# Finer interleaving of the HGRN gate projection with the decay levels, wider level matmuls, and an earlier value projection in even Strassen blocks

A Trainium2 kernel in Tile, reviewed for correctness before it was run.

## The reference

~~~python
import math
import jax, jax.numpy as jnp
from jax import lax
import numpy as np
D_MODEL = 1024
BATCH = 1
SEQ = 2048
DEPTH = 1
DEC_BATCH = 8
DEC_SEQ = 4
PAST_LEN = 8192
PAGE_SIZE = 128
HG_HEADS = 4
HG_DK = 128
HG_DV = 128
HG_FWIDTH = HG_HEADS * HG_DK
HG_WIDTH = HG_HEADS * HG_DV
HG_CHUNK = 64
N_Q = 8
N_KV = 2
HEAD_DIM = 64
GROUP = N_Q // N_KV
WINDOW = 128
ROT_DIM = HEAD_DIM // 4
ROPE_THETA = 500000.0
SWA_WIDTH = N_Q * HEAD_DIM
D_FF = 4 * D_MODEL
EPS = 1e-6
NEG_INF = -1e30
IN_SPLITS = (HG_FWIDTH, HG_FWIDTH, HG_WIDTH, HG_WIDTH, SWA_WIDTH, N_KV * HEAD_DIM, N_KV * HEAD_DIM, D_MODEL, D_MODEL)
D_IN = sum(IN_SPLITS)
kernel_name = "hgrn2_swa_sink_gated_hybrid_step"
def _rmsnorm(x, w):
    xf = x.astype(jnp.float32)
    y = xf * lax.rsqrt(jnp.mean(xf * xf, axis=-1, keepdims=True) + EPS)
    return (y * w.astype(jnp.float32)).astype(x.dtype)
def _rotary(x, pos):
    half = ROT_DIM // 2
    inv = jnp.exp(-math.log(ROPE_THETA) * jnp.arange(half, dtype=jnp.float32) * (2.0 / ROT_DIM))
    ang = pos.astype(jnp.float32)[:, None] * inv[None, :]
    cos = jnp.cos(ang)[:, None, :].astype(x.dtype)
    sin = jnp.sin(ang)[:, None, :].astype(x.dtype)
    x1 = x[..., :half]
    x2 = x[..., half:ROT_DIM]
    return jnp.concatenate([x1 * cos - x2 * sin, x2 * cos + x1 * sin, x[..., ROT_DIM:]], axis=-1)
def _hgrn_recurrence(q, logf, k, v, s0, chunk):
    B, H, T, _ = q.shape
    n = T // chunk
    def blocks(t):
        return t.reshape(B, H, n, chunk, t.shape[-1]).transpose(2, 0, 1, 3, 4)
    causal = jnp.tril(jnp.ones((chunk, chunk), dtype=bool))[:, :, None]
    def step(S, inp):
        qc, lc, kc, vc = inp
        b = jnp.cumsum(lc, axis=-2)
        o_inter = jnp.einsum('bhcd,bhde->bhce', qc * jnp.exp(b), S)
        diff = b[..., :, None, :] - b[..., None, :, :]
        decay = jnp.exp(jnp.where(causal, diff, -jnp.inf))
        attn = jnp.einsum('bhtd,bhtsd,bhsd->bhts', qc, decay, kc)
        o_intra = jnp.einsum('bhts,bhse->bhte', attn, vc)
        bl = b[..., -1:, :]
        S_new = jnp.exp(bl[..., 0, :])[..., None] * S + jnp.einsum('bhsd,bhse->bhde', kc * jnp.exp(bl - b), vc)
        return S_new, o_inter + o_intra
    S, o = lax.scan(step, s0.astype(jnp.float32), (blocks(q), blocks(logf), blocks(k), blocks(v)))
    o = o.transpose(1, 2, 0, 3, 4).reshape(B, H, T, v.shape[-1])
    return o, S
def _sink_attention(q, k, v, mask, sinks):
    s = jnp.einsum('...qhgd,...khd->...hgqk', q.astype(jnp.float32), k.astype(jnp.float32)) * (HEAD_DIM ** -0.5)
    s = jnp.where(mask, s, NEG_INF)
    sink = jnp.broadcast_to(sinks.astype(jnp.float32).reshape(N_KV, GROUP, 1, 1), s.shape[:-1] + (1,))
    p = jax.nn.softmax(jnp.concatenate([s, sink], axis=-1), axis=-1)[..., :-1]
    return jnp.einsum('...hgqk,...khd->...qhgd', p.astype(v.dtype), v)
def _swa_prompt(q, k, v, sinks):
    B, T = q.shape[:2]
    nb = T // WINDOW
    qb = q.reshape(B, nb, WINDOW, N_KV, GROUP, HEAD_DIM)
    kb = k.reshape(B, nb, WINDOW, N_KV, HEAD_DIM)
    vb = v.reshape(B, nb, WINDOW, N_KV, HEAD_DIM)
    padw = ((0, 0), (1, 0), (0, 0), (0, 0), (0, 0))
    k2 = jnp.concatenate([jnp.pad(kb, padw)[:, :-1], kb], axis=2)
    v2 = jnp.concatenate([jnp.pad(vb, padw)[:, :-1], vb], axis=2)
    i = jnp.arange(WINDOW)[:, None]
    j = jnp.arange(2 * WINDOW)[None, :]
    rel = i + WINDOW - j
    kpos = (jnp.arange(nb)[:, None, None] - 1) * WINDOW + j[None]
    mask = (rel >= 0)[None] & (rel < WINDOW)[None] & (kpos >= 0)
    o = _sink_attention(qb, k2, v2, mask[:, None, None], sinks)
    return o.reshape(B, T, SWA_WIDTH)
def _swa_sample(q, k, v, ck, cv, sinks):
    Bd, Tn = q.shape[:2]
    wb = ck.shape[1]
    kall = jnp.concatenate([ck, k], axis=1)
    vall = jnp.concatenate([cv, v], axis=1)
    qpos = PAST_LEN + jnp.arange(Tn)
    kpos = PAST_LEN - wb + jnp.arange(wb + Tn)
    rel = qpos[:, None] - kpos[None, :]
    mask = (rel >= 0) & (rel < WINDOW)
    o = _sink_attention(q.reshape(Bd, Tn, N_KV, GROUP, HEAD_DIM), kall, vall, mask, sinks)
    return o.reshape(Bd, Tn, SWA_WIDTH), kall[:, -wb:], vall[:, -wb:]
def _layer(x, pos, ck, cv, s0, w_in, lb, hg_norm_w, sinks, w_up_a, w_up_b, w_o, n1, n2, w_ff1, w_ff2):
    B, T, _ = x.shape
    h = _rmsnorm(x, n1)
    z = h @ w_in
    hq, hf, hi, hg, sq, sk, sv, ga, gb = jnp.split(z, np.cumsum(IN_SPLITS)[:-1], axis=-1)
    f = lb + (1.0 - lb) * jax.nn.sigmoid(hf.astype(jnp.float32))
    def heads(t, d):
        return t.reshape(B, T, HG_HEADS, d).transpose(0, 2, 1, 3)
    o_hg, s_new = _hgrn_recurrence(heads(hq.astype(jnp.float32), HG_DK), heads(jnp.log(f), HG_DK),
                                   heads(1.0 - f, HG_DK), heads(hi.astype(jnp.float32), HG_DV),
                                   s0, math.gcd(T, HG_CHUNK))
    o_hg = _rmsnorm(o_hg.transpose(0, 2, 1, 3), hg_norm_w)
    y_a = (o_hg.reshape(B, T, HG_WIDTH).astype(x.dtype) * jax.nn.silu(hg)) @ w_up_a
    q = _rotary(sq.reshape(B, T, N_Q, HEAD_DIM), pos)
    k = _rotary(sk.reshape(B, T, N_KV, HEAD_DIM), pos)
    v = sv.reshape(B, T, N_KV, HEAD_DIM)
    if ck is None:
        o_b = _swa_prompt(q, k, v, sinks)
        nk, nv = k[:, -WINDOW:], v[:, -WINDOW:]
    else:
        o_b, nk, nv = _swa_sample(q, k, v, ck, cv, sinks)
    y_b = o_b @ w_up_b
    m = jax.nn.sigmoid(ga) * y_a + jax.nn.sigmoid(gb) * y_b
    x = x + m @ w_o
    h2 = _rmsnorm(x, n2)
    x = x + jnp.square(jax.nn.relu(h2 @ w_ff1)) @ w_ff2
    return x, nk, nv, s_new.astype(x.dtype)
def setup_inputs(seed: int = 0) -> dict:
    key = jax.random.key(seed)
    ks = jax.random.split(key, 18)
    f32 = jnp.float32
    wb = min(WINDOW, PAST_LEN)
    nrm = lambda k, s, sc: jax.random.normal(k, s, f32) * sc
    return {
        "x_prompt": nrm(ks[0], (BATCH, SEQ, D_MODEL), 1.0),
        "x_sample": nrm(ks[1], (DEC_BATCH, DEC_SEQ, D_MODEL), 1.0),
        "cache_swa_k": nrm(ks[2], (DEPTH, DEC_BATCH, wb, N_KV, HEAD_DIM), 1.0),
        "cache_swa_v": nrm(ks[3], (DEPTH, DEC_BATCH, wb, N_KV, HEAD_DIM), 1.0),
        "state_hgrn": nrm(ks[4], (DEPTH, DEC_BATCH, HG_HEADS, HG_DK, HG_DV), 0.3),
        "w_in": nrm(ks[5], (DEPTH, D_MODEL, D_IN), D_MODEL ** -0.5),
        "hgrn_lb_logits": nrm(ks[6], (DEPTH + 1, HG_FWIDTH), 0.5),
        "hgrn_norm_w": 1.0 + nrm(ks[7], (DEPTH, HG_HEADS, HG_DV), 0.02),
        "sinks": nrm(ks[8], (DEPTH, N_Q), 1.0),
        "w_up_a": nrm(ks[9], (DEPTH, HG_WIDTH, D_MODEL), HG_WIDTH ** -0.5),
        "w_up_b": nrm(ks[10], (DEPTH, SWA_WIDTH, D_MODEL), SWA_WIDTH ** -0.5),
        "w_o": nrm(ks[11], (DEPTH, D_MODEL, D_MODEL), D_MODEL ** -0.5),
        "norm1_w": 1.0 + nrm(ks[12], (DEPTH, D_MODEL), 0.02),
        "norm2_w": 1.0 + nrm(ks[13], (DEPTH, D_MODEL), 0.02),
        "w_ff1": nrm(ks[14], (DEPTH, D_MODEL, D_FF), D_MODEL ** -0.5),
        "w_ff2": nrm(ks[15], (DEPTH, D_FF, D_MODEL), D_FF ** -0.5),
        "normf_w": 1.0 + nrm(ks[16], (D_MODEL,), 0.02),
    }
def reference(x_prompt, x_sample, cache_swa_k, cache_swa_v, state_hgrn, w_in, hgrn_lb_logits, hgrn_norm_w,
              sinks, w_up_a, w_up_b, w_o, norm1_w, norm2_w, w_ff1, w_ff2, normf_w):
    lb_all = jnp.cumsum(jax.nn.softmax(hgrn_lb_logits.astype(jnp.float32), axis=0), axis=0)
    bp, tp = x_prompt.shape[:2]
    pos_p = jnp.arange(tp)
    pos_s = PAST_LEN + jnp.arange(x_sample.shape[1])
    xp, xs = x_prompt, x_sample
    kp_l, vp_l, sp_l, ks_l, vs_l, ss_l = [], [], [], [], [], []
    for l in range(DEPTH):
        wl = (w_in[l], lb_all[l], hgrn_norm_w[l], sinks[l], w_up_a[l], w_up_b[l], w_o[l],
              norm1_w[l], norm2_w[l], w_ff1[l], w_ff2[l])
        s0 = jnp.zeros((bp, HG_HEADS, HG_DK, HG_DV), jnp.float32)
        xp, kp, vp, sp = _layer(xp, pos_p, None, None, s0, *wl)
        xs, ksn, vsn, ssn = _layer(xs, pos_s, cache_swa_k[l], cache_swa_v[l], state_hgrn[l], *wl)
        kp_l.append(kp); vp_l.append(vp); sp_l.append(sp)
        ks_l.append(ksn); vs_l.append(vsn); ss_l.append(ssn)
    y_prompt = _rmsnorm(xp, normf_w)
    y_sample = _rmsnorm(xs, normf_w)
    return (y_prompt, y_sample, jnp.stack(kp_l), jnp.stack(vp_l), jnp.stack(sp_l),
            jnp.stack(ks_l), jnp.stack(vs_l), jnp.stack(ss_l))
_drawn_inputs = setup_inputs
def setup_inputs(seed=0):
    import zlib
    import numpy as np
    out = dict(_drawn_inputs(seed))
    spreads = {}
    factors = {'hgrn_norm_w': 21.727,
     'sinks': 200.0,
     'norm2_w': 8.612,
     'normf_w': 23.457,
     'w_up_b': 5.098}
    for name, (base, spread) in spreads.items():
        noise = np.random.default_rng([zlib.crc32(name.encode()), seed]).standard_normal(out[name].shape)
        drawn = base * np.exp(spread * noise) if base else spread * noise
        out[name] = __import__('jax').numpy.asarray(drawn.astype(out[name].dtype))
    for name, factor in factors.items():
        out[name] = (out[name] * factor).astype(out[name].dtype)
    return out
~~~

## The kernel before

This version passed the check below.

Parts that the change does not touch are left out, as marked.

~~~python
from contextlib import ExitStack
import concourse.bass as bass
import concourse.tile as tile
from concourse import mybir
from concourse._compat import with_exitstack
F32 = mybir.dt.float32
F32R = mybir.dt.float32r
BF16 = mybir.dt.bfloat16
U8 = mybir.dt.uint8
AF = mybir.ActivationFunctionType
ALU = mybir.AluOpType
AX = mybir.AxisListType
PSUM = bass.MemoryType.PSUM
P = 128
D = 1024
KD = D // P
HH = 4
NQ = 8
NKV = 2
HD = 64
G = NQ // NKV
SW = NQ * HD
W = 128
DFF = 4 * D
EPS = 1e-6
NEG = -1e30
DB = 8
DS = 4
NS = DB * DS
BT = 512
GC = 256
C_HQ, C_HF, C_HI, C_HG, C_SQ, C_GA, C_GB = 0, 512, 1024, 1536, 2048, 2816, 3840
LEVELS = (1, 2, 4, 8, 16, 32, 64)
# ... lines 34 to 42 left out
):
    nc = tc.nc
    SEQ = xT.shape[1] - NS
# ... lines 46 to 49 left out
    TM = bt + NS
    NTM = ncb + 1
    nsb = nblk // 2
    OPW = 8 * TM
    cp = ctx.enter_context(tc.tile_pool(name="cp", bufs=1))
    big = ctx.enter_context(tc.tile_pool(name="big", bufs=1))
    cm_ctx = ExitStack()
    wp = ctx.enter_context(tc.tile_pool(name="wp", bufs=1))
    pp = ctx.enter_context(tc.tile_pool(name="pp", bufs=1, space=PSUM))
    cm = cm_ctx.enter_context(tc.tile_pool(name="cm", bufs=1, reuse_waits="tile"))
    def op(slot, dt, name):
        return big.tile([P, OPW], dt, tag=f"o{slot}", name=name)
    def wtile(dt, name):
        return wp.tile([P, 1024], dt, tag="w", bufs=12, name=name)
    def psum(tag, bufs, name):
        return pp.tile([P, 512], F32, tag=tag, bufs=bufs, name=name)
    def mm_ps(name):
        return psum("mm", 2, name)
    def tp_ps(name):
# ... lines 69 to 74 left out
    def t4(name, dt=F32):
        return wk.tile([P, 1024], dt, tag="t4", bufs=3, name=name)
    def t2(name):
        return wk.tile([P, 512], F32, tag="t2", bufs=3, name=name)
    def small(name, n, bufs=4):
        return wk.tile([P, n], F32, tag=f"s{n}", bufs=bufs, name=name)
    cols = cp.tile([P, c_cols.shape[1]], F32, name="cols")
    nc.gpsimd.dma_start(cols, c_cols)
    n1c, n2c, l0, l1, nfc = cols[:, 0:8], cols[:, 8:16], cols[:, 16:20], cols[:, 20:24], cols[:, 28:36]
    ident = cp.tile([P, P], F32, name="ident")
    nc.gpsimd.dma_start(ident, c_id)
    negh = cp.tile([P, 1], F32, name="negh")
    nc.gpsimd.memset(negh, -0.5)
    neg = cm.tile([P, 1], F32, name="neg")
    nc.gpsimd.memset(neg, NEG)
    cf = cm.tile([P, c_f32.shape[1]], F32, name="cf")
# ... lines 91 to 95 left out
    cu = cm.tile([P, c_msk.shape[1]], U8, name="cu")
# ... lines 97 to 102 left out
    rot = cm.tile([P, SEQ // P + 1, 32], F32, name="rot")
    nc.gpsimd.dma_start(rot, c_rot.rearrange("p (c r) -> p c r", r=32))
    st = cm.tile([P, HH, P], F32, name="state")
    v_last = cm.tile([P, P], F32, name="v_last")
    k_last = cm.tile([P, P], F32, name="k_last")
# ... lines 108 to 114 left out
    def split_w(raw, name):
        wh, wl = wtile(F32R, "h_" + name), wtile(F32R, "l_" + name)
        split_out(wh, wl, raw)
        return wh, wl
    def split_in(hi, lo):
        nc.scalar.copy(hi, F(lo))
        nc.vector.tensor_tensor(lo, F(lo), F(hi), ALU.subtract)
    def unit_rows(w, k0, a, c0, nc_, name):
        src = w[k0 * P:(k0 + a) * P, c0:c0 + nc_].rearrange("(k p) c -> p k c", p=P)
        return unit([(0, P, src)], a, name)
    def gemm_T(ps, n, wts, acts, t0):
        nk = len(wts)
        for k in range(nk):
# ... lines 128 to 163 left out
    def sum_sq(dst, src, n, junk=None):
        if junk is None:
            junk = wk.tile([P, 1024], BF16, tag="junk", bufs=1, name="junk")
        nc.scalar.activation(junk[0:src.shape[0], 0:n], src, AF.Square, accum_out=dst)
    WT = {256: 128, 512: 128, 264: 88, 528: 88, 544: 68}
    def stat(rs, sq, n, name, ring=tp_ps):
        w = WT[n]
        nt = n // w
# ... lines 172 to 177 left out
        nc.gpsimd.tensor_tensor(rs, rs, negh[0:w].broadcast_to([w, nt]), ALU.pow)
    def spread(dst, rs, n, name, ring=tp_ps):
        w = WT[n]
        for t0, ln in chunks_of(n):
# ... lines 182 to 205 left out
    def split_out(dh, dl, src):
        nc.scalar.copy(dh, src)
        nc.vector.tensor_tensor(dl, src, F(dh), ALU.subtract)
    def prod(ps, wv, av, k0, t0, n, first, last=True):
        for k in range(4):
            wh, wl = wv[:, 0, k, k0:k0 + P], wv[:, 1, k, k0:k0 + P]
# ... lines 212 to 249 left out
    class Unit:
# ... lines 251 to 254 left out
        def st(u, name):
            return u.st_(u.ln, f"{name}_{u.N}")
        def mm(u, ps, wn, an, first):
            prod(ps, u.w[wn], u.A[an], 0, u.t0, u.ln, first, True)
        def snap(u, name):
# ... lines 260 to 264 left out
            return x
        def a(u, chain=True):
            pB = (u.ring if chain else sw_ps)("fB_" + u.N)[:, 0:u.ln]
            u.mm(pB, "B11", "A11", True)
# ... lines 269 to 331 left out
    def geometry(bi):
        smp = bi == nblk - 1
        ns = NS if smp else 0
        T = bt + ns
# ... lines 336 to 343 left out
    def start_T(bi):
        T = geometry(bi)[2]
# ... lines 346 to 352 left out
    NZ = HH + 2 * KD
# ... lines 354 to 357 left out
    def lo_(v):
        return F(v)[:, 1]
    def kmaj(x, r0, nk, c0, n):
        return x[r0 * P:(r0 + nk) * P, c0:c0 + n].rearrange("(k p) t -> p k t", p=P)
    hT_next = [opT(0, g, "hT") for g in range(2)]
    wk_ctx = ExitStack()
    wk = wk_ctx.enter_context(tc.tile_pool(name="wk0", bufs=1, reuse_waits="tile"))
    na_bufs = 2
    def wk_tmp(tag, name):
        if tag == "ns":
            return small(name, 8)
        return wk.tile([P, TM], F32, tag=tag, bufs=(na_bufs if tag == "na" else 1), name=name) if tag == "na" or na_bufs == 3 else t2(name)
# ... lines 370 to 378 left out
    rs0 = cm.tile([P, 2, ncb], F32, name="rs0")
    rb0 = wk_tmp("na", "rb_first")[:, 0:bt]
    def first_split(i):
        for k in (2 * i, 2 * i + 1):
            hi, lo = (hT_next[k // 4][:, s, k % 4] for s in range(2))
            nc.scalar.activation(hi, x0[:, k], AF.Copy, scale=n1c[:, k:k + 1])
            nc.vector.scalar_tensor_tensor(lo, x0[:, k], n1c[:, k:k + 1], F(hi), ALU.mult, ALU.subtract)
    def first_stat(i, wl):
        if i < KD // 2 - 1:
            return
# ... lines 389 to 396 left out
    lbw = cm.tile([P, 6, HH], F32, name="lbw")
# ... lines 398 to 407 left out
    hn5 = cm.tile([P, HH], F32, name="hn5")
    nc.vector.tensor_scalar(hn5, cols[:, 24:28], 0.5, None, ALU.mult)
    snk = cm.tile([P, NQ], F32, name="snk")
    nc.gpsimd.dma_start(snk, sinks[0].partition_broadcast(P))
    NP = DFF // P // 2
# ... lines 413 to 429 left out
    class Stat:
        def __init__(u, c0, n, name):
            u.c0, u.n, u.N = c0, n, name
            u.rs = cm.tile([P, 8], F32, name=f"rs_{name}")[0:WT[n], 0:n // WT[n]]
            u.todo = [lambda: u.load(0)] + [lambda k=k: [u.add(), u.load(k)] for k in range(1, KD)] + [lambda: [u.add(), stat(u.rs, u.acc, u.n, u.N)]]
        def load(u, k):
            u.x = wk.tile([P, TM], F32, tag="nx", bufs=2, name=f"nx_{u.N}{k}")[:, 0:u.n]
# ... lines 437 to 439 left out
        def add(u):
            nc.scalar.activation(u.x if u.acc is not None else u.first(), u.x, AF.Square)
            if u.acc is None:
                u.acc = u.a
            else:
                tt(u.acc, u.acc, u.x, ALU.add)
        def first(u):
            u.a = wk_tmp("na", f"na_{u.N}")[:, 0:u.n]
            return u.a
    stats = {"h1": Stat(bt, bt, "h1")}
    for o in range(2):
        stats[f"z{o}"] = Stat(off[1] + o * Ths[1], Ths[1], f"z{o}")
    side = {0: [[f] for f in stats["h1"].todo], 1: [[f, g] for f, g in zip(stats["z0"].todo, [None] + stats["z1"].todo)] + [[None, stats["z1"].todo[-1]]]}
    def side_next(b):
        if side.get(b):
# ... lines 455 to 457 left out
    def none():
        pass
    late = []
    steps = (("A12", "B21"), ("S1", "T1"), ("S4", "B22"), ("S3", "T3"), ("A11", "B11"), ("S2", "T2"), ("A22", "T4"))
    def ff_sums(b, v, r, k):
# ... lines 463 to 465 left out
        a11, a12, a21, a22, s1, s2 = r
        if v is not None:
            split_k(v, k, a11)
            split_k(v, 4 + k, a12)
# ... lines 470 to 473 left out
        for n, x in (("S2", s2), ("S1", s1), ("S3", a21), ("S4", a12)):
            nc.gpsimd.dma_start(sd[b][n][k * P:(k + 1) * P, :], x)
    def op_load(b, v, x, r0, c0, now=True):
        out = []
        for k in range(0, 4, 2):
            nc.gpsimd.dma_start(lo_(v)[:, k:k + 2], kmaj(x, r0 + k, 2, c0, Ths[b]))
            out.append(lambda k=k: split_in(v[:, 0, k:k + 2], v[:, 1, k:k + 2]))
            if now:
# ... lines 482 to 487 left out
    for bi in range(nblk):
        smp, ns, T, segs, halves, tiles = geometry(bi)
        B = f"b{bi}"
        def pieces(s0_, n):
            out = []
            if smp and s0_ < NS:
                out.append(("s", 0, NS, 0))
                if n > NS:
                    out.append(("p", NS, n - NS, s0_ + NS - NS))
            else:
                out.append(("p", 0, n, s0_ - ns))
            return out
        odd = bi % 2 == 1
        sb = bi // 2
        hT_cur = hT_next
        chunks = chunks_of(Ths[sb])
        zs = sb > 0
        h_acts = [(hT_cur[k // 4][:, 0, k % 4, :], hT_cur[k // 4][:, 1, k % 4, :]) for k in range(KD)]
        def lay():
            n4 = 4 * bt
            W0 = op(2, F32, "W0_" + B)
            W1 = op(3, F32, "W1_" + B)
            s0W = W0[:, 2 * n4:2 * n4 + 8 * NS].rearrange("p (x h t) -> p x h t", x=2, h=HH)
            s1W = W1[:, 2 * n4:2 * n4 + 8 * NS].rearrange("p (x h t) -> p x h t", x=2, h=HH)
            big4 = [w[:, i * n4:(i + 1) * n4].rearrange("p (h t) -> p h t", h=HH) for w in (W0, W1) for i in range(2)]
            SV = op(4, F32, "SV_" + B)
            qT = SV[:, 0:4 * T].rearrange("p (g t) -> p g t", g=G)
            vN = SV[:, 4 * TM:4 * TM + 512 * ncb].rearrange("p (c e) -> p c e", e=512)
            qkv = op(5, F32, "qkv_" + B)[:, 0:len(tiles) * 768].rearrange("p (c e) -> p c e", e=768)
            return big4, (s0W[:, 0], s0W[:, 1], s1W[:, 0], s1W[:, 1]), W1[:, n4:2 * n4], SV, qT, vN, qkv
        def colT(c0, h, name, fn, ring=mm_ps, then=None):
            wh, wl = unit_rows(w_in, 0, KD, c0 + h * P, P, name)
            for (t0, n) in segs:
                ps = ring(f"ps_{name}_{t0}")
                gemm_T(ps, n, [(wh[:, k, :], wl[:, k, :]) for k in range(KD)], h_acts, t0)
                if then is not None:
                    then()
                for (kind, o, ln, d0) in pieces(t0, n):
                    fn(ps[:, o:o + ln], kind, d0, ln, h)
        def scaled(o, ps, d0, ln):
            if bi > 0:
                return ps
            tt(o, ps, rb0[:, d0:d0 + ln], ALU.mult)
            return o
        def ev_f(ps, kind, d0, ln, h):
            fx, kx = (fS, kS) if kind == "s" else (fW, kW)
            fo, ko = fx[:, h, d0:d0 + ln], kx[:, h, d0:d0 + ln]
            nc.scalar.activation(fo, scaled(fo, ps, d0, ln), AF.Tanh, scale=0.5)
            nc.vector.tensor_scalar(fo, fo, f_b[:, h:h + 1], f_a[:, h:h + 1], ALU.mult, ALU.add)
            nc.vector.tensor_scalar(ko, fo, -1.0, 1.0, ALU.mult, ALU.add)
        def ev_q(ps, kind, d0, ln, h):
            qx = qS if kind == "s" else qW
            o = qx[:, h, d0:d0 + ln]
            if scaled(o, ps, d0, ln) is ps:
                nc.scalar.copy(o, ps)
        def ev_g(ps, kind, d0, ln, h):
            gx = fS if kind == "s" else fW
            go = gx[:, h, d0:d0 + ln]
# ... lines 546 to 549 left out
            nc.vector.scalar_tensor_tensor(go, tg[:, 0:ln], 1.0, go, ALU.add, ALU.mult)
        def colN(c0, name, fn, hook=None):
            us = [unit_rows(w_in, 4 * i, 4, c0, 256, f"{name}{i}") for i in range(2)]
            wts = [(us[k // 4][0][:, k % 4, :], us[k // 4][1][:, k % 4, :]) for k in range(KD)]
            for (kind, r0, nr, c) in tiles:
                ps = mm_ps(f"ps_{name}_{c}")
                gemm_N(ps, 256, wts, h_acts, r0, nr)
                fn(ps[0:nr, 0:256], kind, c, nr)
                if hook is not None:
                    hook()
        def colN512(c0, name, fn, hook=None, pre=None):
            rings = [mm_ps, mm_ps, hg_ps, hg_ps, sw_ps]
            ps = [rings[i](f"ps_{name}_{t[3]}") for i, t in enumerate(tiles)]
            gemm_NK(w_in, c0, [(p, t[1], t[2]) for p, t in zip(ps, tiles)], h_acts, name, hook, pre)
            for p, (kind, r0, nr, c) in zip(ps, tiles):
                fn(p[0:nr], kind, c, nr)
        def hgrn_levels(q, k, f, at, levels, nt, L, name, res, mem):
            nch = max(nt // L, 1)
            ni = HH * nch
            nb = L // 32
            def chv(x, h, c):
                return x[:, h, c * L:(c + 1) * L]
            goff = (0, HH * nt // 2)
# ... lines 573 to 575 left out
            else:
                dg = at
            nc.gpsimd.memset(at[0:L], 0.0)
            gcur = f
            yield True
            for li, m in enumerate(levels):
                a = nt // (2 * m)
                qm = q.rearrange("p h (a n) -> p h a n", n=2 * m)[:, :, :, m - 1:2 * m - 1]
                k5 = k.rearrange("p h (a two m) -> p h a two m", two=2, m=m)
                g4 = gcur.rearrange("p h (a two) -> p h a two", two=2)
                lv = hg_ps(f"lv_{name}_{m}")
                nn = max(m, 16)
                ac = L // (2 * m)
                for i in range(ni):
                    h, c = divmod(i, nch)
                    for s_ in range(0, L, 32):
                        if m >= 32 and s_ % (2 * m) >= m:
                            continue
                        an = max(16 // m, 1)
                        a0 = c * ac + s_ // (2 * m)
                        nc.tensor.matmul(
                            lv[s_:s_ + 32, i * nn:(i + 1) * nn].rearrange("p (a m) -> p a m", m=m),
                            chv(k, h, c)[:, s_:s_ + 32], qm[:, h, a0:a0 + an, :], start=True, stop=True)
                gl = g4[:, :, :, 0].unsqueeze(3).broadcast_to([P, HH, a, m])
                gr = g4[:, :, :, 1].unsqueeze(3).broadcast_to([P, HH, a, m])
                nc.vector.tensor_tensor(qm, qm, gl, ALU.mult)
                nc.vector.tensor_tensor(k5[:, :, :, 0, :], k5[:, :, :, 0, :], gr, ALU.mult)
                gn = mem[:, goff[li % 2]:goff[li % 2] + HH * a].rearrange("p (h a) -> p h a", h=HH)
                nc.vector.tensor_tensor(gn, g4[:, :, :, 0], g4[:, :, :, 1], ALU.mult)
                gcur = gn
                lvi = lv[:, 0:ni * nn].rearrange("p (h c t) -> p h c t", h=HH, c=nch)
                atc = at.rearrange("p h (c t) -> p h c t", t=L)
                if m >= 32:
                    for s_ in range(0, L, 2 * m):
                        nc.scalar.copy(atc[s_:s_ + m, :, :, s_ + m - 1:s_ + 2 * m - 1], lvi[s_:s_ + m])
                else:
                    lm = lmask[0:L, li * 16:(li + 1) * 16].rearrange("p (a m) -> p a m", m=m)
                    nc.vector.copy_predicated(
                        dg[0:L].rearrange("p i (a n) -> p i a n", n=2 * m)[:, :, :, m - 1:2 * m - 1],
                        lm.unsqueeze(1).broadcast_to([L, ni, 16 // m, m]),
                        lv[0:L, 0:ni * 16].rearrange("p (i a m) -> p i a m", i=ni, m=m))
                    if m == 16:
                        dgc = dg.rearrange("p (h c) t -> p h c t", h=HH)
                        for s_ in range(0, L, 32):
                            nc.scalar.copy(atc[s_:s_ + 32, :, :, s_:s_ + 31], dgc[s_:s_ + 32, :, :, 0:31])
                yield True
            n2 = 2 * levels[-1]
            an = L // n2
            lx = sw_ps(f"lx_{name}")
            q5 = q.rearrange("p h (a n) -> p h a n", n=n2)[:, :, :, n2 - 1]
            a5 = at[0:L].rearrange("p h (a n) -> p h a n", n=n2)[:, :, :, n2 - 1]
            for i in range(ni):
                h, c = divmod(i, nch)
                for s_ in range(0, L, 32):
                    nc.tensor.matmul(lx[s_:s_ + 32, i * an:(i + 1) * an], chv(k, h, c)[:, s_:s_ + 32], q5[:, h, c * an:(c + 1) * an], start=True, stop=True)
            l5 = lx[0:L, 0:ni * an].rearrange("p (h a) -> p h a", h=HH)
            if an == 1:
                nc.scalar.copy(a5, l5)
            else:
                nc.vector.tensor_tensor(a5, l5, m_b[0:L].unsqueeze(1).broadcast_to([L, HH, an]), ALU.mult)
            nc.vector.tensor_tensor(q5, q5, gcur, ALU.mult)
            res.append(gcur)
        def ev_v(ps, kind, c, nr):
            if bi == 0:
                nc.scalar.activation(vN[:, c, :], ps, AF.Copy, scale=rs0[:, 0, c:c + 1])
            else:
                nc.scalar.copy(vS if kind == "s" else vN[:, c, :], ps)
        def qk_in(ps):
            return ps.rearrange("p (v g d) -> p v g d", g=G, v=NKV)
        def qk_out(x):
            return x.rearrange("p (g v d) -> p v g d", g=G, v=NKV)
        if zs and not odd:
            stage = [wk.tile([P, 768], F32, tag="stg", bufs=4, name=f"stg{c}") for c in range(ncb)]
# ... lines 649 to 653 left out
            colN(C_SQ + 512, f"skv{B}", st_skv)
            while late:
                late.pop(0)()
            colN512(C_SQ, f"sq{B}", st_sq)
            Th = Ths[sb]
            r0, r1 = z_half
            A = {"A11": hT_cur[0], "A12": hT_cur[1], "S1": opT(sb, 2, "zS1"), "S2": opT(sb, 3, "zS2"), "S3": opT(sb, 6, "zS3")}
            for k in range(4):
                a11, a12, a21, a22 = r0[:, k], r0[:, 4 + k], r1[:, k], r1[:, 4 + k]
                s1, s2 = (wk.tile([P, Th], F32, tag="zs", bufs=4, name=f"z{g}{k}") for g in ("s1", "s2"))
# ... lines 664 to 675 left out
            with tc.tile_pool(name=f"zp{sb}", bufs=1, reuse_waits="tile") as zp:
                def z_fin(u, blk, x, ps=None):
                    o, nh = int(blk[1]) - 1, int(blk[2]) - 1
                    zi = 2 * u.n + nh
                    if zi >= HH:
                        nc.scalar.activation(x, x if ps is None else ps, AF.Tanh, scale=0.5)
                    elif ps is not None:
                        nc.scalar.copy(x, ps)
                    q = nc.scalar if zi >= HH else nc.gpsimd
                    c0 = o * Th + u.t0
                    q.dma_start(zd[sb][zi * P:(zi + 1) * P, c0:c0 + u.ln], x)
                def z_src(n, kh):
                    zi = 2 * n
                    c0 = C_HQ + zi * P if zi < HH else (C_GB + (zi - HH) * P if zi < HH + KD else C_GA + (zi - HH - KD) * P)
                    return w_in[kh * 4 * P:(kh + 1) * 4 * P, c0:c0 + 2 * P]
                def z_st(ln, name):
                    return zp.tile([P, ln], F32, tag="st", bufs=(16 if len(chunks) == 1 else 15), name=name)
                strassen_T(f"z{sb}", NZ // 2, z_src, chunks, A,
                           z_st, z_fin, 6 if len(chunks) == 1 else 10, lambda i: None, none, False,
                           lambda dt, name: zp.tile([P, 1024], dt, tag="we", bufs=(1 if len(chunks) == 1 else 4), name=name))
            wk_ctx = ExitStack()
            wk = wk_ctx.enter_context(tc.tile_pool(name=f"wk{sb}", bufs=1, reuse_waits="tile"))
            na_bufs = 1
        z0 = bt if odd else 0
        (qW, kW, fW, aW), (qS, kS, fS, aS), aflat, SV, qT, vN, qkv = lay()
        if smp:
            vS = wk.tile([NS, 512], F32, tag="vS", name="vS")
        if smp and zs:
            nc.gpsimd.dma_start(qS, zd[sb][0:HH * P, z0:z0 + NS].rearrange("(h p) t -> p h t", p=P))
        def ev_sq(ps, kind, c, nr):
            ti = c if kind == "p" else ncb
            nc.scalar.activation(qk_out(qkv[0:nr, ti, 0:512]), qk_in(ps), AF.Copy, scale=HD ** -0.5 if bi else rs0[:, 1, c:c + 1])
        def ev_skv(ps, kind, c, nr):
            ti = c if kind == "p" else ncb
            nc.scalar.activation(qkv[0:nr, ti, 512:768], ps, AF.Copy, scale=1.0 if bi else rs0[:, 0, c:c + 1])
        if not zs:
            colN512(C_HI, f"hi{B}", ev_v, *((None, None) if bi else (first_stat, first_split)))
            while late:
                late.pop(0)()
            for h in range(HH):
                first = bi == 0 and h < 2
                colT(C_HQ, h, f"hq{B}{h}", ev_q, sw_ps if first else mm_ps, (lambda: spread(rb0, rs0[:, 0], bt, "first")) if first and h == 0 else None)
        if odd or not zs:
            colN512(C_SQ, f"sq{B}", ev_sq)
            while late:
                late.pop(0)()
            colN(C_SQ + 512, f"skv{B}", ev_skv)
        else:
            for c in range(ncb):
                nc.gpsimd.dma_start(qkv[:, c, :], zqk[sb][c * P:(c + 1) * P, :])
        ob = op(6, F32R, "ob_" + B)[:, 0:8 * T].rearrange("p (s k t) -> p s k t", s=2, k=4)
        def rotary_T(ti, nr, rr, r0, name):
            v = qkv[0:nr, ti, 0:640].rearrange("p (h d) -> p h d", d=HD)
            x16, xa, xb = v[:, :, 0:16], v[:, :, 0:8], v[:, :, 8:16]
            cc = rr[0:nr, 0:16].unsqueeze(1).broadcast_to([nr, 10, 16])
            sa = rr[0:nr, 16:24].unsqueeze(1).broadcast_to([nr, 10, 8])
            sb = rr[0:nr, 24:32].unsqueeze(1).broadcast_to([nr, 10, 8])
            r1 = small("r1_" + name, 160, 1)[0:nr].rearrange("p (h d) -> p h d", d=16)
            nc.gpsimd.tensor_tensor(r1[:, :, 0:8], xb, sa, ALU.mult)
            nc.gpsimd.tensor_tensor(r1[:, :, 8:16], xa, sb, ALU.mult)
            nc.gpsimd.tensor_tensor(x16, x16, cc, ALU.mult)
            nc.gpsimd.tensor_tensor(x16, x16, r1, ALU.add)
            tp = tp_ps("qT_" + name)
            for g in range(G):
                nc.tensor.transpose(tp[:, g * P:g * P + nr], qkv[0:nr, ti, g * P:(g + 1) * P], ident[0:nr, 0:nr])
            nc.scalar.copy(qT[:, :, r0:r0 + nr], tp.rearrange("p (g t) -> p g t", g=G)[:, :, 0:nr])
            tk = tp_ps("kT_" + name)
            nc.tensor.transpose(tk[:, 0:nr], qkv[0:nr, ti, 512:640], ident[0:nr, 0:nr])
            kt = wk.tile([P, P], F32, tag="kt", bufs=4, name="kt_" + name)
            nc.scalar.copy(kt[:, 0:nr], tk[:, 0:nr])
            return kt
        if smp:
# ... lines 748 to 750 left out
            kv_new = wk.tile([NS, 2 * P], F32, tag="kv_new", name="kv_new")
# ... lines 752 to 764 left out
            qbd = wk.tile([P, DB * 144], F32, tag="qbd", name="qbd")
            nc.gpsimd.memset(qbd, 0.0)
            qs = wk.tile([P, P], F32, tag="kt", bufs=4, name="qs")
# ... lines 768 to 775 left out
            nc.vector.tensor_reduce(srows, sg.rearrange("p (v g) -> p v g", v=NKV), AX.X, ALU.add)
            po = psum("hg", 2, "po_s")
            vc = t4("vc")
            nc.sync.dma_start(vc.rearrange("p (b e) -> p b e", b=DB), cv[0].rearrange("b w v d -> w b (v d)"))
            for kv in range(NKV):
                pr = slice(kv * HD, (kv + 1) * HD)
                sp = sw_ps(f"sps{kv}")
                for b in range(DB):
                    nc.tensor.matmul(sp[:, 0:P], qbd[pr, b * P:(b + 1) * P], kcT[pr, b * P:(b + 1) * P], start=(b == 0), stop=(b == DB - 1))
                nc.tensor.matmul(sp[:, P:P + NS], qs[pr, :], kt[pr, 0:NS], start=True, stop=True)
                srow = srows[:, kv:kv + 1]
                s = t2(f"ss{kv}")[:, 0:P + NS]
                nc.scalar.copy(s, sp[:, 0:P + NS])
                nc.vector.copy_predicated(s, u_smp, neg.broadcast_to([P, P + NS]))
                mx = small(f"mxs{kv}", 1)
                nc.vector.tensor_reduce(mx, s, AX.X, ALU.max)
                nc.vector.tensor_tensor(mx, mx, srow, ALU.max)
                es = small(f"ess{kv}", 1)
                nc.vector.tensor_tensor(es, srow, mx, ALU.subtract)
# ... lines 795 to 807 left out
                o = po[kv * HD:(kv + 1) * HD, 0:P]
                nc.tensor.matmul(o, qkv[0:NS, ncb, 640 + kv * HD:640 + (kv + 1) * HD], pT[0:NS, P:2 * P], start=True, stop=False)
                for b in range(DB):
                    nc.tensor.matmul(o[:, b * 16:(b + 1) * 16], vc[:, b * P + kv * HD:b * P + (kv + 1) * HD], pT[:, b * 16:(b + 1) * 16], start=False, stop=(b == DB - 1))
# ... lines 812 to 817 left out
        def swa_scores(c):
            cg = bi * ncb + c
            r0 = ns + c * P
            N = f"{B}c{c}"
            kt = rotary_T(c, P, rot[:, cg, :], r0, N)
# ... lines 823 to 831 left out
            for gp in range(2):
                sps = [sw_ps(f"sp_{N}_{gp}_{kv}").rearrange("p (j h k) -> p j h k", j=2, h=2) for kv in range(NKV)]
                for j in range(2):
                    g = gp * 2 + j
                    for w in range(nj):
                        for kv in range(NKV):
                            pr = slice(kv * HD, (kv + 1) * HD)
                            nc.tensor.matmul(sps[kv][:, w, j, :], qT[pr, g, r0:r0 + P], kts[c - w][pr, :], start=True, stop=True)
                for kv in range(NKV):
                    sh = s3[:, kv * G + gp * 2:kv * G + gp * 2 + 2, :]
# ... lines 842 to 847 left out
            mx = small("mx_" + N, 8)
            nc.vector.tensor_reduce(mx, s3, AX.X, ALU.max)
            nc.vector.tensor_tensor(mx, mx, snk, ALU.max)
            es = small("es_" + N, 8)
            nc.vector.tensor_tensor(es, snk, mx, ALU.subtract)
# ... lines 853 to 860 left out
        def swa_values(c):
            cg = bi * ncb + c
            r0 = ns + c * P
            N = f"{B}c{c}"
            nj = 1 if cg == 0 else 2
# ... lines 866 to 875 left out
                nc.vector.tensor_tensor(pc[:, 0:512].rearrange("p (g t) -> p g t", g=G), tp3, m_cur.unsqueeze(1).broadcast_to([P, G, P]), ALU.mult)
                if nj == 2:
                    nc.vector.tensor_tensor(pc[:, 512:1024].rearrange("p (g t) -> p g t", g=G), tp3, m_prev.unsqueeze(1).broadcast_to([P, G, P]), ALU.mult)
            for w in range(nj):
                for kv in range(NKV):
                    nc.tensor.matmul(po[kv * HD:(kv + 1) * HD, :], vs_[c - w][:, kv * HD:(kv + 1) * HD], pcs[kv][:, w * 512:(w + 1) * 512], start=(w == 0), stop=(w == nj - 1))
            split_out(ob[:, 0, :, r0:r0 + P], ob[:, 1, :, r0:r0 + P], po.rearrange("p (g t) -> p g t", g=G))
        for c in range(ncb + 1):
            if c < ncb:
                swa_scores(c)
            if c > 0:
                swa_values(c - 1)
        if not smp:
            nc.gpsimd.tensor_copy(k_last, kts[ncb - 1])
            nc.gpsimd.tensor_copy(v_last, vs_[ncb - 1])
        if zs:
            nc.gpsimd.dma_start(qW, kmaj(zd[sb], 0, HH, z0 + ns, bt))
            colN512(C_HI, f"hi{B}", ev_v)
        for h in range(HH):
            colT(C_HF, h, f"hf{B}{h}", ev_f)
        pb = op(5, F32, "pb_" + B)[:, 0:KD * T].rearrange("p (k t) -> p k t", k=KD)
        gc = min(GC, bt)
        gens, hres, sres = [], [], []
        for gi in range(bt // gc):
            sl = slice(gi * gc, (gi + 1) * gc)
            res = []
            hres.append(res)
            gens.append(hgrn_levels(qW[:, :, sl], kW[:, :, sl], fW[:, :, sl], aW[:, :, sl], LEVELS, gc, P, f"{B}g{gi}", res, SV[:, gi * 1024:(gi + 1) * 1024]))
        if smp:
            gens.append(hgrn_levels(qS, kS, fS, aS, LEVELS[:2], NS, NS, f"{B}s", sres, SV[:, 2048:2144] if bt > gc else SV[:, 1024:1120]))
        rnd, hg_at = 0, (2, 3, 4, 6)
        while gens:
            gens = [g for g in gens if next(g, None) is not None]
            if zs and rnd == 0:
                for j in range(0, KD, 2):
                    nc.gpsimd.dma_start(pb[:, j:j + 2, :], kmaj(zd[sb], HH + j, 2, z0, T))
            if rnd in hg_at:
                h = hg_at.index(rnd)
                colT(C_HG, h, f"hg{B}{h}", ev_g)
            rnd += 1
        def hgrn_out(ops, nr, name):
            ssq = small("oss_" + name, 4)
            for h in range(HH):
                sum_sq(ssq[0:nr, h:h + 1], ops[0:nr, h * P:(h + 1) * P], P)
            rs = small("ors_" + name, 4)
            rstd_of(rs[0:nr], ssq[0:nr], P)
            on = t2("on_" + name)
            nc.vector.tensor_tensor(
                on[0:nr].rearrange("p (h e) -> p h e", h=HH), ops[0:nr].rearrange("p (h e) -> p h e", h=HH),
                rs[0:nr].unsqueeze(2).broadcast_to([nr, HH, P]), ALU.mult)
            return on
        def hgrn_tail(on, nr, gx, g0, name):
            tp = tp_ps("oT_" + name)
            for h in range(HH):
                nc.tensor.transpose(tp[:, h * P:h * P + nr], on[0:nr, h * P:(h + 1) * P], ident[0:nr, 0:nr])
# ... lines 931 to 940 left out
        for c in range(ncb):
            cg = bi * ncb + c
            N = f"{B}o{c}"
            gch = gc // P
            gl = hres[c // gch][0]
            cc = c % gch
            ops = hg_ps("o_" + N)
            for h in range(HH):
                nc.tensor.matmul(ops[:, h * P:(h + 1) * P], aW[:, h, c * P:(c + 1) * P], vN[:, c, h * P:(h + 1) * P], start=True, stop=(cg == 0))
                if cg > 0:
                    nc.tensor.matmul(ops[:, h * P:(h + 1) * P], qW[:, h, c * P:(c + 1) * P], st[:, h, :], start=False, stop=True)
            kn = k_natural(kW, c * P, P, N)
            ups = hg_ps("u_" + N)
            for h in range(HH):
                nc.tensor.matmul(ups[:, h * P:(h + 1) * P], kn[:, h * P:(h + 1) * P], vN[:, c, h * P:(h + 1) * P], start=True, stop=True)
            if cg == 0:
                nc.vector.tensor_copy(st.rearrange("p h e -> p (h e)"), ups)
# ... lines 958 to 960 left out
            on = hgrn_out(ops, P, N)
            if tail is not None:
                hgrn_tail(*tail)
            tail = (on, P, fW, c * P, N)
        if smp:
# ... lines 966 to 969 left out
            qb = wk.tile([P, HH, DB * 36], F32, tag="qbd", name="qb")
# ... lines 971 to 973 left out
            for h in range(HH):
                S0 = t4(f"S0_{h}")
                S03 = S0.rearrange("p (b e) -> p b e", b=DB)
                nc.sync.dma_start(S03, s0[0].rearrange("b h d e -> d h b e")[:, h])
                nc.tensor.matmul(ops[0:NS, h * P:(h + 1) * P], aS[0:NS, h, :], vS[:, h * P:(h + 1) * P], start=True, stop=False)
                for b in range(DB):
                    nc.tensor.matmul(ops[0:NS, h * P:(h + 1) * P], qb[:, h, b * NS:(b + 1) * NS], S03[:, b, :], start=False, stop=(b == DB - 1))
# ... lines 981 to 986 left out
                for half in range(2):
                    ups = sw_ps(f"us_{h}_{half}")
                    nc.tensor.matmul(ups, kn[0:NS, h * P:(h + 1) * P], vb[0:NS, half * 512:(half + 1) * 512], start=True, stop=True)
                    nc.vector.tensor_tensor(S0[:, half * 512:(half + 1) * 512], S0[:, half * 512:(half + 1) * 512], ups, ALU.add)
                nc.sync.dma_start(nss[0].rearrange("b h d e -> d h b e")[:, h], S03)
# ... lines 992 to 994 left out
        hgrn_tail(*tail)
        if zs:
            ga = op(1, F32, "ga_" + B)[:, 0:KD * T].rearrange("p (k t) -> p k t", k=KD)
        for j in range(0, KD if zs else 0, 2):
            nc.gpsimd.dma_start(ga[:, j:j + 2, :], kmaj(zd[sb], HH + KD + j, 2, z0, T))
        b_acts = [(ob[:, 0, k, :], ob[:, 1, k, :]) for k in range(4)]
        def gate(c0, j, uu, acts, dst, z):
            js = slice((j % 2) * P, (j % 2 + 1) * P)
            if not zs:
                gu = unit_rows(w_in, 0, KD, c0 + j * P, P, f"g{z}{B}{j}")
            for i, (t0, n) in enumerate(segs):
                o = dst(j, t0, n)
                if not zs:
# ... lines 1008 to 1046 left out
        if odd:
            wk_ctx.close()
            wk_ctx = ExitStack()
            wk = wk_ctx.enter_context(tc.tile_pool(name=f"wo{sb}", bufs=1, reuse_waits="tile"))
# ... lines 1051 to 1124 left out
        while todo:
            todo.pop(0)()
        def h2_out(n2=n2, x1=x1, sb=sb, z0=z0, T=T):
            n2.end()
            for k in range(KD):
# ... lines 1130 to 1135 left out
    class Fin:
        def __init__(f, c0, ln, y, x, ns, q, ring=tp_ps):
            f.ring, f.c0, f.ln, f.y, f.x, f.ns, f.q, f.acc, f.N = ring, c0, ln, y, x, ns, q, None, f"y{c0}"
        def sq(f, *js):
# ... lines 1140 to 1158 left out
    for sb in range(nsb):
# ... lines 1160 to 1165 left out
        NP = DFF // P // 2
        KG = NP // 4
        OPS = ("A11", "A12", "A22", "S1", "S2", "S3", "S4")
        us = {o: [tc.dram_tile([4 * P, Th], F32, name=f"u_{o}_{g}_{sb}") for g in range(KG)] for o in OPS}
        with tc.tile_pool(name=f"f1_{sb}", bufs=1, reuse_waits="tile") as fp:
# ... lines 1171 to 1180 left out
            else:
                f1.x = lambda r: fp.tile([P, f1.ln], F32, tag="fa" if r == "acc" else "fs", name=f"fx_{r}")
                f1.ns = lambda name: fp.tile([P, 8], F32, tag="ns", name=name)
# ... lines 1184 to 1209 left out
            strassen_T(f"f{sb}", NP, lambda n, kh: w1[kh * 4 * P:(kh + 1) * 4 * P, 2 * n * P:2 * (n + 1) * P],
                       chunks, ff_ops,
                       lambda ln, name: fp.tile([P, ln], F32, tag="st", bufs=12 * len(chunks), name=name),
                       f1_fin, 6 if len(chunks) == 1 else 10, early, mid, True, lambda dt, name: fp.tile([P, 1024], dt, tag="we", bufs=2, name=name))
# ... lines 1214 to 1224 left out
        with tc.tile_pool(name=f"f2_{sb}", bufs=1, reuse_waits="tile") as fp:
            if last:
                y1, xo = None, raw8(6, Th, f"xo{sb}")
            else:
                y1, xo = raw8(6, Th, f"y1_{sb}"), fp.tile([P, 6, Ths[sb + 1]], F32, name=f"xo{sb}")
            yacc = [[y1[:, j] if o and not last else fp.tile([P, Th], F32, tag=f"y{o}{j}", name=f"y{o}{j}_{sb}") for j in range(KD)] for o in range(2)]
            def f2_ns(name):
                return fp.tile([P, 8], F32, tag="ns", bufs=2, name=name)
# ... lines 1233 to 1240 left out
            def w2_blk(o, k0, nk, c0, nc_, name):
# ... lines 1242 to 1251 left out
                N = f"w2{o}_{name}"
# ... lines 1253 to 1261 left out
            def u_load(o, g):
# ... lines 1263 to 1266 left out
                return av
            def gemm2(ps, wh, wl, av, t0, ln, k, first, lastk, cont=False):
                ah, al = av[:, 0, k, t0:t0 + ln], av[:, 1, k, t0:t0 + ln]
                nc.tensor.matmul(ps, wh, ah, start=first, stop=False, skip_group_check=cont)
# ... lines 1271 to 1353 left out
_INS = ["cache_swa_k", "cache_swa_v", "state_hgrn", "w_in", "sinks", "w_up_a", "w_up_b", "w_o", "w_ff1", "w_ff2"]
_OUTS = ["y_prompt", "y_sample", "new_k_prompt", "new_v_prompt", "new_s_prompt", "new_k_sample", "new_v_sample", "new_s_sample"]
_DEV = ["yT"] + _OUTS[2:]
# ... lines 1357 to 1398 left out
def build(inputs):
# ... lines 1400 to 1405 left out
    args = [nc.dram_tensor(n, a.shape, mybir.dt.from_np(a.dtype), kind="ExternalInput").ap() for n, a in arrays.items()]
    for n, s in zip(_DEV, _shapes(arrays)):
        args.append(nc.dram_tensor("out_" + n, s, F32, kind="ExternalOutput").ap())
# ... lines 1409 to 1418 left out
~~~

## The change

The change aims to keep TensorE fed during the HGRN level recursion, which is bound by VectorE and ScalarE. The column projection becomes a generator that yields after each k step. The gate projection is then spread evenly over the level rounds by a column budget, where it used to run as four whole projections. Level matmuls that share a moving operand are merged into one wider matmul. In even blocks of the later super block, the query load and the value projection move ahead of the attention so that they overlap it.

~~~diff
--- before.py
+++ after.py
@@ -514,17 +514,27 @@
             qT = SV[:, 0:4 * T].rearrange("p (g t) -> p g t", g=G)
             vN = SV[:, 4 * TM:4 * TM + 512 * ncb].rearrange("p (c e) -> p c e", e=512)
             qkv = op(5, F32, "qkv_" + B)[:, 0:len(tiles) * 768].rearrange("p (c e) -> p c e", e=768)
             return big4, (s0W[:, 0], s0W[:, 1], s1W[:, 0], s1W[:, 1]), W1[:, n4:2 * n4], SV, qT, vN, qkv
-        def colT(c0, h, name, fn, ring=mm_ps, then=None):
+        def colT_steps(c0, h, name, fn, ring=mm_ps, then=None):
             wh, wl = unit_rows(w_in, 0, KD, c0 + h * P, P, name)
             for (t0, n) in segs:
                 ps = ring(f"ps_{name}_{t0}")
-                gemm_T(ps, n, [(wh[:, k, :], wl[:, k, :]) for k in range(KD)], h_acts, t0)
+                for k in range(KD):
+                    rh, rl = (x[:, t0:t0 + n] for x in h_acts[k])
+                    nc.tensor.matmul(ps[:, 0:n], wh[:, k, :], rh, start=(k == 0), stop=False)
+                    nc.tensor.matmul(ps[:, 0:n], wh[:, k, :], rl, start=False, stop=False)
+                    nc.tensor.matmul(ps[:, 0:n], wl[:, k, :], rh, start=False, stop=(k == KD - 1))
+                    if k < KD - 1:
+                        yield n
                 if then is not None:
                     then()
                 for (kind, o, ln, d0) in pieces(t0, n):
                     fn(ps[:, o:o + ln], kind, d0, ln, h)
+                yield n
+        def colT(*a):
+            for _ in colT_steps(*a):
+                pass
         def scaled(o, ps, d0, ln):
             if bi > 0:
                 return ps
             tt(o, ps, rb0[:, d0:d0 + ln], ALU.mult)
@@ -587,16 +597,17 @@
                 nn = max(m, 16)
                 ac = L // (2 * m)
                 for i in range(ni):
                     h, c = divmod(i, nch)
-                    for s_ in range(0, L, 32):
+                    rows = max(m, 32)
+                    for s_ in range(0, L, rows):
                         if m >= 32 and s_ % (2 * m) >= m:
                             continue
                         an = max(16 // m, 1)
                         a0 = c * ac + s_ // (2 * m)
                         nc.tensor.matmul(
-                            lv[s_:s_ + 32, i * nn:(i + 1) * nn].rearrange("p (a m) -> p a m", m=m),
-                            chv(k, h, c)[:, s_:s_ + 32], qm[:, h, a0:a0 + an, :], start=True, stop=True)
+                            lv[s_:s_ + rows, i * nn:(i + 1) * nn].rearrange("p (a m) -> p a m", m=m),
+                            chv(k, h, c)[:, s_:s_ + rows], qm[:, h, a0:a0 + an, :], start=True, stop=True)
                 gl = g4[:, :, :, 0].unsqueeze(3).broadcast_to([P, HH, a, m])
                 gr = g4[:, :, :, 1].unsqueeze(3).broadcast_to([P, HH, a, m])
                 nc.vector.tensor_tensor(qm, qm, gl, ALU.mult)
                 nc.vector.tensor_tensor(k5[:, :, :, 0, :], k5[:, :, :, 0, :], gr, ALU.mult)
@@ -625,10 +636,9 @@
             q5 = q.rearrange("p h (a n) -> p h a n", n=n2)[:, :, :, n2 - 1]
             a5 = at[0:L].rearrange("p h (a n) -> p h a n", n=n2)[:, :, :, n2 - 1]
             for i in range(ni):
                 h, c = divmod(i, nch)
-                for s_ in range(0, L, 32):
-                    nc.tensor.matmul(lx[s_:s_ + 32, i * an:(i + 1) * an], chv(k, h, c)[:, s_:s_ + 32], q5[:, h, c * an:(c + 1) * an], start=True, stop=True)
+                nc.tensor.matmul(lx[0:L, i * an:(i + 1) * an], chv(k, h, c), q5[:, h, c * an:(c + 1) * an], start=True, stop=True)
             l5 = lx[0:L, 0:ni * an].rearrange("p (h a) -> p h a", h=HH)
             if an == 1:
                 nc.scalar.copy(a5, l5)
             else:
@@ -722,8 +732,10 @@
             colN(C_SQ + 512, f"skv{B}", ev_skv)
         else:
             for c in range(ncb):
                 nc.gpsimd.dma_start(qkv[:, c, :], zqk[sb][c * P:(c + 1) * P, :])
+            nc.gpsimd.dma_start(qW, kmaj(zd[sb], 0, HH, z0 + ns, bt))
+            colN512(C_HI, f"hi{B}", ev_v)
         ob = op(6, F32R, "ob_" + B)[:, 0:8 * T].rearrange("p (s k t) -> p s k t", s=2, k=4)
         def rotary_T(ti, nr, rr, r0, name):
             v = qkv[0:nr, ti, 0:640].rearrange("p (h d) -> p h d", d=HD)
             x16, xa, xb = v[:, :, 0:16], v[:, :, 0:8], v[:, :, 8:16]
@@ -887,9 +899,9 @@
                 swa_values(c - 1)
         if not smp:
             nc.gpsimd.tensor_copy(k_last, kts[ncb - 1])
             nc.gpsimd.tensor_copy(v_last, vs_[ncb - 1])
-        if zs:
+        if zs and odd:
             nc.gpsimd.dma_start(qW, kmaj(zd[sb], 0, HH, z0 + ns, bt))
             colN512(C_HI, f"hi{B}", ev_v)
         for h in range(HH):
             colT(C_HF, h, f"hf{B}{h}", ev_f)
@@ -902,18 +914,28 @@
             hres.append(res)
             gens.append(hgrn_levels(qW[:, :, sl], kW[:, :, sl], fW[:, :, sl], aW[:, :, sl], LEVELS, gc, P, f"{B}g{gi}", res, SV[:, gi * 1024:(gi + 1) * 1024]))
         if smp:
             gens.append(hgrn_levels(qS, kS, fS, aS, LEVELS[:2], NS, NS, f"{B}s", sres, SV[:, 2048:2144] if bt > gc else SV[:, 1024:1120]))
-        rnd, hg_at = 0, (2, 3, 4, 6)
-        while gens:
-            gens = [g for g in gens if next(g, None) is not None]
+        def hg_steps():
+            for h in range(HH):
+                yield from colT_steps(C_HG, h, f"hg{B}{h}", ev_g)
+        hg, cols_due, cols_done = hg_steps(), 0, 0
+        rounds = len(LEVELS) + 1
+        for rnd in range(rounds + 1):
+            for gi, g in enumerate(gens):
+                next(g, None)
+                if rnd > 0 and gi < bt // gc:
+                    cols_due += HH * KD * T // (rounds * (bt // gc)) + 1
+                    while cols_done < cols_due:
+                        n = next(hg, None)
+                        if n is None:
+                            break
+                        cols_done += n
             if zs and rnd == 0:
                 for j in range(0, KD, 2):
                     nc.gpsimd.dma_start(pb[:, j:j + 2, :], kmaj(zd[sb], HH + j, 2, z0, T))
-            if rnd in hg_at:
-                h = hg_at.index(rnd)
-                colT(C_HG, h, f"hg{B}{h}", ev_g)
-            rnd += 1
+        for _ in hg:
+            pass
         def hgrn_out(ops, nr, name):
             ssq = small("oss_" + name, 4)
             for h in range(HH):
                 sum_sq(ssq[0:nr, h:h + 1], ops[0:nr, h * P:(h + 1) * P], P)
~~~

## The check

The check is the build for the chip, then a run in the instruction-level simulator with its race detector on. The run must end, and the outputs must be finite and agree with the reference within bounds. The ways it can end:

A. it passes
B. a data race: two accesses to the same memory (SBUF, PSUM or DRAM) that nothing orders, a PSUM bank conflict among them
C. a semaphore race: a wait that different increments can meet, or an increment or clear that is not ordered with a wait and can change what the wait sees
D. deadlock or hang: instructions wait on each other for ever, whether the build finds the cycle, the simulator stops, or the run times out
E. NaN or inf turns up in an output or on the way
F. wrong values: finite, but they differ from the reference by more than the check allows
G. a read of memory that was never written or still holds another tile's data, or an access out of bounds
H. the build refuses the kernel: no space, an operand or instruction that the hardware rules do not allow, or a check of the builder such as low-precision accumulation
I. the chip stops the program with an error

## The review, before the run

**Level matmuls.** For m ≤ 32, `rows` is 32 and nothing changes. For m = 64 the two 32-row pieces had the same `a0`, because 32 // 128 = 0, so one 64-row matmul writes the same block. `lvi[s_:s_ + m]` reads rows 0 to 63. For `lx`, every 32-row piece used the same `q5` slice, so the merge is exact for L = 128 and for L = 32. Safe.

**PSUM.** `colT_steps` keeps one "mm" bank open while the levels write "hg" and "sw" banks. Groups that are open together are therefore in different banks. `start` is set only at k = 0, and `stop` only on the last `wl` product. Safe.

**Generator counts.** A prompt generator yields once and then once for each of 7 levels. Its ninth `next` runs the tail, and `range(rounds + 1)` gives nine. The sample generator ends on its third `next`, and later calls return None. `for _ in hg` drains what remains. Safe.

**Earlier `qW` and `vN`.** The moved branch is `zs and not odd`, which is never the sample block, so `ns` = 0. `vN` starts at column 4*TM of `SV`, beyond `qT`. In the path without `zs`, `qW` and `vN` are already live during attention, so attention cannot be using them as scratch. The odd case keeps its old place. Safe.

**Gate output over the forget gate.** This place deserves the least trust. `ev_g` writes its result into `fS` or `fW` (`gx = fS if kind == "s" else fW`). `hgrn_levels` reads those same bytes as `f`: `gcur = f` precedes the first yield, and level 0 consumes it in round 1. From level 1 on, `gcur` lives in `mem`. So a safe rule is that no `ev_g` may be traced before every generator has run round 1. The old `hg_at = (2, 3, 4, 6)` ensured that. The new loop starts gate work in round 1, between generators, and relies on the budget to keep the first `ev_g` late enough.

Blocks without samples, T = 512:
- Each share is 32*512 // 16 + 1 = 1025 columns.
- With one 512-wide segment, round 1 runs 3 and then 5 of the 8 steps. The first `ev_g` falls in round 2.
- With 256-wide segments it would fall after the second generator's level 0.
- Either is safe.

The last block, with samples, T = 544:
- `gens` is [g0, g1, gS], with gS last.
- `segs` is not shown. `WT[544] = 68`, together with `spread` walking `chunks_of(n)`, would fit two segments of 272, which the count below assumes. The sample columns come first, since `pieces` puts "s" at offset 0.
- Each share is 17408 // 16 + 1 = 1089.
- After g0 in round 1 the budget is 1089, and with 272-column segments 5 steps run.
- After g1 the budget is 2178. With 272-column segments, eight steps give 2176, so the loop takes a ninth.
- The eighth step ends the first segment of head 0 and calls `ev_g`. With 272-column segments, that call overwrites `fS[:, 0, 0:32]` and `fW[:, 0, 0:240]`.
- `fW` has already been read by g0 and g1.
- gS runs its level 0 only after this, so it reads the silu gate of head 0 as its forget factors.

A segment split of 32 + 512 fails even sooner. Only a first segment of 312 columns or more avoids it.

Tile orders these accesses in the order the code writes them, so neither a race nor stale memory is reported. The bytes are written and finite. The bad factor multiplies `qS` and `kS` of head 0 and enters `gcur`, which goes to `sres` as the decay of the incoming state. `new_s_sample` and `y_sample` would be wrong for head 0 by far more than rounding. The prompt outputs stay right.

**Space and deadlock.** There are no new tags or larger tiles. Each ring's earlier tiles are released by work written before the next use.

The remaining doubt is the hidden definition of `segs`.

A 0.16, B 0.02, C 0.01, D 0.03, E 0.02, F 0.73, G 0.01, H 0.02, I 0.00

Forecast: F

## The result

The version gave wrong values.

~~~text
output 0 (1, 2048, 1024): relative error 2.381e-06 (under 2e-2 is asked for); farthest at (0, 1181, 595): 26.55559730529785 for 26.55491828918457
output 1 (8, 4, 1024): relative error 7.347e-01 (under 2e-2 is asked for); farthest at (6, 2, 523): -22.472007751464844 for 57.53548049926758
output 2 (1, 1, 128, 2, 64): relative error 4.452e-07 (under 2e-2 is asked for); farthest at (0, 0, 6, 0, 38): 2.3311126232147217 for 2.3311147689819336
output 3 (1, 1, 128, 2, 64): relative error 4.365e-07 (under 2e-2 is asked for); farthest at (0, 0, 47, 0, 32): 2.726884603500366 for 2.726881742477417
output 4 (1, 1, 4, 128, 128): relative error 1.195e-06 (under 2e-2 is asked for); farthest at (0, 0, 1, 122, 44): -1.324428915977478 for -1.3244214057922363
output 5 (1, 8, 128, 2, 64): relative error 8.316e-08 (under 2e-2 is asked for); farthest at (0, 1, 126, 0, 12): -0.49245208501815796 for -0.492448627948761
output 6 (1, 8, 128, 2, 64): relative error 7.832e-08 (under 2e-2 is asked for); farthest at (0, 6, 127, 1, 19): -1.4016793966293335 for -1.4016770124435425
output 7 (1, 8, 4, 128, 128): relative error 6.624e+03 (under 2e-2 is asked for); farthest at (0, 5, 0, 68, 78): -213161.0 for -0.6041841506958008
~~~

## Why

**Cause.** The gate projection's epilogue overwrites the forget factors before the sample generator has read them. `ev_g` writes into the tiles that hold `f` (`gx = fS if kind == "s" else fW`). Each generator takes `gcur = f` before its first yield. It reads `f` only at level 0, during its second `next`, which is round 1. From level 1 on, `gcur = gn` lies in `mem`. So `ev_g` may write a column only after the generator that reads that column has run round 1; waiting until every generator has run round 1 ensures this.

The old loop kept that rule: `hg_at = (2, 3, 4, 6)` first called `colT(C_HG, ...)` after all generators had finished round 1. The new loop starts at `if rnd > 0 and gi < bt // gc:`, inside the walk over `gens`. The sample generator gS was appended last.

**Arithmetic.** Take the last block with bt = 512 and T = 544.
- Each share is 4*8*544 // 16 + 1 = 1089 columns.
- After g0 in round 1, 1089 columns are due. After g1, 2178 are due.
- The definition of `segs` is left out. If the segments are 272 + 272, g0 is followed by 5 steps (1360 columns).
- Seven steps make 1904, still below 2178, so the loop takes the eighth. That step ends head 0's first segment and calls `ev_g`, which writes `fS[:, 0, 0:32]`.
- Only then does gS run level 0, and it reads gate values as head 0's decays.

With 32 + 512 the write comes earlier, after g0. Either split spoils all 32 sample columns of head 0 and, before gS's level 0, no other head.

**Match with the run.** Output 7 (`new_s_sample`) is farthest off in head 0, at (0, 5, 0, 68, 78), with -213161.0 for -0.604. True forget factors lie between 0 and 1, so their product cannot enlarge a state. Gate values can be negative or large. The bad factors multiply `qS` and `kS`, and four of them multiply into `sres`. Output 1 (`y_sample`) is off by only 0.73, which fits `hgrn_out` normalising each head. Outputs 0 and 4 are right: g0 and g1 had both read `fW` before `ev_g` touched it. Outputs 2, 3, 5 and 6 come from the attention and do not use `f`.

**Why nothing else objected.** Dependencies follow the order in which the code writes the accesses. The early write is ordered before the read, so it is no race, and the bytes are initialised and finite.

**Unrelated lines.** The wider level matmuls do not alter the sample path: its levels are `LEVELS[:2]`, where `rows` stays 32, and with L = 32 the `lx` loop was already one matmul. The moved `qW` load and `C_HI` projection run only in even blocks, while the sample block is odd and keeps its old place. Output 0, which uses both changes and `colT_steps`, agrees.

**Repair (none shown; not run).** Change the guard to `if rnd > 1 and gi < bt // gc:`. Every generator has then read `f` before the first gate step, whatever the segment split. This cures the order. Fourteen shares of 1089 give 15246 of 17408 columns, and `for _ in hg` drains the rest.

**Not settled.** The run does not tell 272 + 272 from 32 + 512. The exact size of the wrong values depends on lines of `ev_g` that are left out. Only the farthest element is printed, so the run does not show that heads 1 to 3 are right.

## On a chip

It would do the same harm on a chip: the overwrite stands in the program's own order, so correct synchronisation enforces it, and the sample state and output would be wrong with no error raised. This rests on the code; no chip run is shown.

## The review in hindsight

The review was right, and the deciding step was to treat `fS` and `fW` each as one buffer with two meanings. It stated the rule that "no `ev_g` may be traced before every generator has run round 1" and then tested the new budget against that rule block by block. The count for the last block, with shares of 1089, 2178 due after g1 and gS last in `gens`, put `ev_g` ahead of gS's level 0.

It also predicted the pattern: `new_s_sample` wrong in head 0, `y_sample` wrong through head 0, prompt outputs right. The printed errors agree as far as they go.

It reached the 272-column segments by inference from `WT[544] = 68`, because `segs` is left out. It covered that doubt by computing that only a first segment of 312 columns or more escapes, and by noting that 32 + 512 fails too. The result excludes a long first segment but does not choose between the short ones. One slip shows, without effect on the forecast: the review lets the sample generator end on its third `next`, but with one yield at the start and one for each of two levels it ends on its fourth.

## What to carry to other kernels

When a change splits a block of work into steps and interleaves them by a budget, list every buffer that the steps overwrite and find the last read of its old contents in each partner. Then count the budget against that read for every block shape, including the odd one with an extra partner at the end of the list. A builder that orders accesses as written faithfully orders a too-early overwrite, so the race detector stays silent and the fault shows up in the values. Where reuse must wait for a phase to end, gate it on the phase and not on a column count.
